# A change to a kernel

A Trainium2 kernel in Tile for eight cores. Each change is traced through the code before it is run; then its result is given, and at the end why.

## The inputs

From the reference program:

~~~python
D_MODEL = 2048
BATCH = 1
SEQ = 256
DEPTH = 1
ATTN_HEADS = 16
ATTN_HEAD_DIM = 128
ATTN_W = ATTN_HEADS * ATTN_HEAD_DIM
SSM_HEADS = 32
SSM_HEAD_DIM = 64
SSM_W = SSM_HEADS * SSM_HEAD_DIM
MIX_W = ATTN_W + SSM_W
SSM_GROUPS = 8
SSM_HEADS_PER_GROUP = SSM_HEADS // SSM_GROUPS
SSM_STATE = 128
CONV_WIDTH = 5
CONV_DIM = SSM_W + 2 * SSM_GROUPS * SSM_STATE
CHUNK = 128
IN_W = 3 * ATTN_W + SSM_W + CONV_DIM + 2 * SSM_HEADS
DILATED_PATTERNS = ((128, 1), (512, 4), (2048, 16))
BLK = 64
NUM_BUCKETS = 32
MAX_DISTANCE = 1024
NEG_INF = -1e30
D_FF = 4 * D_MODEL
EPS = 1e-6
kernel_name = "hybrid_dilated_attn_ssd_block"
_drawn_inputs = setup_float32
def setup_float32(seed: int = 0) -> dict:
    key = jax.random.key(0)
    ks = jax.random.split(key, 20)
    f32 = jnp.float32
    nrm = lambda k, shape, s: jax.random.normal(k, shape, f32) * s
    dt0 = jnp.exp(jax.random.uniform(ks[8], (DEPTH, 2, SSM_HEADS), f32,
                                     math.log(1e-3), math.log(1e-1)))
    return {
        "x": nrm(ks[0], (BATCH, SEQ, D_MODEL), 1.0),
        "norm_mix_g": 1.0 + nrm(ks[1], (DEPTH, D_MODEL), 0.02),
        "w_in": nrm(ks[2], (DEPTH, D_MODEL, IN_W), D_MODEL ** -0.5),
        "q_norm_g": 1.0 + nrm(ks[3], (DEPTH, ATTN_HEAD_DIM), 0.02),
        "k_norm_g": 1.0 + nrm(ks[4], (DEPTH, ATTN_HEAD_DIM), 0.02),
        "rel_bias": nrm(ks[5], (NUM_BUCKETS, ATTN_HEADS), 0.5),
        "conv_w": nrm(ks[6], (DEPTH, CONV_WIDTH, CONV_DIM), CONV_WIDTH ** -0.5),
        "conv_b": nrm(ks[7], (DEPTH, CONV_DIM), 0.01),
        "dt_bias": dt0 + jnp.log(-jnp.expm1(-dt0)),
        "a_log": jnp.log(jax.random.uniform(ks[9], (DEPTH, 2, SSM_HEADS), f32, 1.0, 16.0)),
        "d_skip": 1.0 + nrm(ks[10], (DEPTH, SSM_HEADS), 0.1),
        "ssd_norm_g": 1.0 + nrm(ks[11], (DEPTH, SSM_W), 0.02),
        "w_out": nrm(ks[12], (DEPTH, MIX_W, D_MODEL), MIX_W ** -0.5),
        "norm_mlp_g": 1.0 + nrm(ks[13], (DEPTH, D_MODEL), 0.02),
        "w_up": nrm(ks[14], (DEPTH, D_MODEL, D_FF), D_MODEL ** -0.5),
        "w_down": nrm(ks[15], (DEPTH, D_FF, D_MODEL), D_FF ** -0.5),
    }
def setup_float32(seed=0):
    import zlib
    import numpy as np
    out = dict(_drawn_inputs(seed))
    spreads = {}
    factors = {'norm_mix_g': 2.921,
     'q_norm_g': 8.0,
     'k_norm_g': 8.0,
     'conv_b': 5.512,
     'ssd_norm_g': 4.533,
     'norm_mlp_g': 3.404}
    for name, (base, spread) in spreads.items():
        noise = np.random.default_rng([zlib.crc32(name.encode()), seed]).standard_normal(out[name].shape)
        drawn = base * np.exp(spread * noise) if base else spread * noise
        out[name] = __import__('jax').numpy.asarray(drawn.astype(out[name].dtype))
    for name, factor in factors.items():
        out[name] = (out[name] * factor).astype(out[name].dtype)
    return out
def setup_inputs():
    return {k: jnp.asarray(v).astype(jnp.bfloat16) for k, v in setup_float32(0).items()}
~~~

## The kernel

This version passes the check below.

~~~python
import math
import numpy as np
import ml_dtypes
import concourse.bass as bass
import concourse.tile as tile
from concourse import mybir
BF = mybir.dt.bfloat16
F32 = mybir.dt.float32
AL = mybir.AluOpType
AF = mybir.ActivationFunctionType
AX = mybir.AxisListType
FR = mybir.dt.float32r
EPS = 1e-6
GROUPS = [list(range(8))]
def input_shard_spec():
    c = ("core_a", "core_b", "hbm")
    return {
        "rel_bias": (None, c),
        "dt_bias": (None, None, c),
        "a_log": (None, None, c),
        "d_skip": (None, c),
        "ssd_norm_g": (None, c),
        "norm_mlp_g": (None, c),
        "w_out": (None, None, c),
        "w_up": (None, None, c),
        "w_down": (None, None, c),
    }
def _consts():
    i = np.arange(128)
    eye = np.eye(128, dtype=np.float32)
    rev = eye[::-1]
    up = (i[:, None] <= i[None, :]).astype(np.float32)
    lo = (i[:, None] >= i[None, :]).astype(np.float32)
    one = np.ones((128, 128), np.float32)
    mats = [up, one, lo]
    big = np.concatenate(mats, axis=1).astype(ml_dtypes.bfloat16)
    eye = np.concatenate([eye, rev], axis=1)
    d = np.arange(512) - 255
    nb, max_exact = 16, 8
    n = np.abs(d)
    nf = np.maximum(n, 1).astype(np.float32)
    large = max_exact + (np.log(nf / np.float32(max_exact)) / np.float32(math.log(1024 / max_exact))
                         * np.float32(nb - max_exact)).astype(np.int32)
    large = np.minimum(large, nb - 1)
    bucket = (d > 0) * nb + np.where(n < max_exact, n, large)
    onehot = (np.arange(32)[:, None] == bucket[None, :]).astype(np.float32)
    mult = (n <= 64).astype(np.int64) + (d % 4 == 0) + (d % 16 == 0)
    logc = np.where(mult > 0, np.log(np.maximum(mult, 1)), -1e30).astype(np.float32)
    hi = logc.astype(ml_dtypes.bfloat16).astype(np.float32)
    lo_ = np.where(mult > 0, logc - hi, 0.0)
    onehot = np.concatenate([onehot, hi[None], lo_[None]]).astype(ml_dtypes.bfloat16)
    return eye.astype(ml_dtypes.bfloat16), big, onehot
def kernel(tc, ins, outs):
    nc = tc.nc
    eye_np, big_np, onehot_np = _consts()
    eye_d = nc.inline_tensor(eye_np, name="ceye")
    big_d = nc.inline_tensor(big_np, name="cbig")
    onehot_d = nc.inline_tensor(onehot_np, name="conehot")
    x, w_in = ins["x"], ins["w_in"]
    out = outs[0]
    with (
        tc.sbuf_pool(name="sb", bufs=1) as sb,
        tc.psum_pool(name="ps", bufs=8) as pp,
        tc.tile_pool(name="dr", bufs=1, space=bass.MemoryType.DRAM) as dr,
        tc.manual_schedule(engines={mybir.EngineType.PE}),
    ):
        def ps(name, dt=F32):
            return pp.tile([128, 512] if dt == F32 else [128, 1024], dt, name=name, tag="ps")
        def rsqrt(o, i, bias=0.0):
            nc.scalar.activation(o, i, AF.Ln, bias=bias)
            return nc.scalar.activation(o, o, AF.Exp, scale=-0.5)
        def dep(cls, inst, deps):
            for d in deps:
                tc.add_manual_dep(inst.ins, d.ins.name,
                                  mybir.DependencyInfo(cls, mybir.DependencyReason.DATA), reason="order")
            return inst
        def after(inst, *deps):
            return dep(mybir.DependencyClass.Sync, inst, deps)
        def behind(inst, *deps):
            return dep(mybir.DependencyClass.NoSync, inst, deps)
        nc.scalar.preload_act_table_set("natural_log_exp_and_others")
        eps = sb.tile([128, 1], F32, name="eps")
        nc.vector.memset(eps[:], EPS)
        warm = sb.tile([128, 512], BF, name="warm", tag="ysq")
        nc.vector.memset(warm[:], 0.0)
        xt = sb.tile([128, 2, 2048], BF, name="xt", tag="xt")
        def xload(q, g):
            q.dma_start(out=xt[:, :, g * 512:(g + 1) * 512],
                        in_=x[0, :, g * 512:(g + 1) * 512].rearrange("(t p) c -> p t c", p=128))
        xload(nc.sync, 0)
        xload(nc.sync, 1)
        eyes = sb.tile([128, 256], BF, name="eyes")
        nc.scalar.dma_start(out=eyes[:], in_=eye_d[:, :])
        ident, rev = eyes[:, 0:128], eyes[:, 128:256]
        grow = sb.tile([16, 128], BF, name="grow")
        nc.scalar.dma_start(out=grow[:], in_=ins["norm_mix_g"][0, :].rearrange("(r c) -> r c", c=128))
        xload(nc.scalar, 2)
        xload(nc.scalar, 3)
        relb = sb.tile([34, 2], BF, name="relb")
        nc.vector.memset(relb[32:34, :], 1.0)
        nc.scalar.dma_start(out=relb[0:32, :], in_=ins["rel_bias"][:, :])
        onehot = sb.tile([34, 512], BF, name="onehot", tag="oh")
        nc.scalar.dma_start(out=onehot[:], in_=onehot_d[:, :])
        pid = nc.sync.partition_id()
        pidg = nc.gpsimd.partition_id()
        wqk = sb.tile([128, 2, 16, 256], BF, name="wqk", tag="wqk")
        wq, wk = wqk[:, 0], wqk[:, 1]
        wct = sb.tile([128, 16, 512], BF, name="wc", tag="wc")
        wc = wct[:]
        wB = sb.tile([128, 2, 16, 256], BF, name="wB", tag="wB")
        wv, wz = wB[:, 0], wB[:, 1]
        wdt = sb.tile([128, 16, 8], BF, name="wdt")
        def wload(dst, start, n, i, kk=8):
            nc.sync.dma_start(
                out=dst[:, i * kk:(i + 1) * kk, :],
                in_=w_in[0, i * kk * 128:(i + 1) * kk * 128, bass.ds(start, n)].rearrange("(k p) c -> p k c", p=128))
        wload(wq, pid * 256, 256, 0, 4)
        wload(wq, pid * 256, 256, 1, 4)
        wload(wk, pid * 256 + 2048, 256, 0)
        wload(wq, pid * 256, 256, 1)
        wload(wk, pid * 256 + 2048, 256, 1)
        for i in range(2):
            wload(wc[:, :, 0:256], pid * 256 + 8192, 256, i)
        for d in range(2):
            nc.sync.dma_start(out=wdt[:, :, 4 * d:4 * d + 4],
                              in_=w_in[0, :, bass.ds(pid * 4 + 12288 + 32 * d, 4)].rearrange("(k p) c -> p k c", p=128))
        for i in range(2):
            wload(wc[:, :, 256:384], pid * 128 + 10240, 128, i)
            wload(wc[:, :, 384:512], pid * 128 + 11264, 128, i)
        prow = sb.tile([4, 128], BF, name="prow")
        nc.sync.dma_start(out=prow[0:2, :], in_=ins["norm_mlp_g"][0, :].rearrange("(r c) -> r c", c=128))
        nc.sync.dma_start(out=prow[2:4, :], in_=ins["ssd_norm_g"][0, :].rearrange("(r c) -> r c", c=128))
        dsk = sb.tile([128, 4], BF, name="dsk")
        nc.sync.dma_start(out=dsk[:], in_=ins["d_skip"][0:1, :].to_broadcast([128, 4]))
        for i in range(2):
            wload(wz, pid * 256 + 6144, 256, i)
        for i in range(2):
            wload(wv, pid * 256 + 4096, 256, i)
        crow = sb.tile([20, 128], BF, name="crow")
        for c in range(4):
            off = [0, 128, 2048, 3072][c]
            step = 256 if c < 2 else 128
            nc.gpsimd.dma_start(out=crow[c * 5:5 + c * 5, :],
                                in_=ins["conv_w"][0, :, bass.ds(pidg * step + off, 128)])
        dtb = sb.tile([128, 8], BF, name="dtb")
        nc.gpsimd.dma_start(out=dtb[:], in_=ins["dt_bias"][0:1].rearrange("o d h -> o (d h)").to_broadcast([128, 8]))
        alog = sb.tile([128, 8], BF, name="alog")
        nc.gpsimd.dma_start(out=alog[:], in_=ins["a_log"][0:1].rearrange("o d h -> o (d h)").to_broadcast([128, 8]))
        gqk = sb.tile([2, 128], BF, name="gqk")
        nc.gpsimd.dma_start(out=gqk[0:1, :], in_=ins["q_norm_g"][:, :])
        nc.gpsimd.dma_start(out=gqk[1:2, :], in_=ins["k_norm_g"][:, :])
        cst = sb.tile([128, 384], BF, name="cst")
        nc.gpsimd.dma_start(out=cst[:], in_=big_d[:, :])
        U, ones, L_ = [cst[:, i * 128:(i + 1) * 128] for i in range(3)]
        wo = sb.tile([128, 32, 256], BF, name="wo")
        for i in (2, 3, 0, 1):
            nc.sync.dma_start(out=wo[:, i * 8:(i + 1) * 8, :],
                              in_=ins["w_out"][0, i * 1024:(i + 1) * 1024, :].rearrange("(k p) c -> p k c", p=128))
        wu = sb.tile([128, 16, 1024], BF, name="wu")
        wuv = wu[:].rearrange("p (r c) n -> c p r n", c=2)
        wus = ins["w_up"][0].rearrange("(r c p) n -> c p r n", c=2, p=128)
        def load_up(c, i):
            return nc.sync.dma_start(out=wuv[c, :, i * 2:(i + 1) * 2, :], in_=wus[c, :, i * 2:(i + 1) * 2, :])
        for i in range(4):
            load_up(i // 4, i % 4)
        uplate = [lambda i=i: load_up(1, i) for i in range(4)]
        onesrow = sb.tile([1, 256], BF, name="onesrow")
        nc.vector.memset(onesrow[:], 0.5)
        o256 = sb.tile([128, 128], BF, name="o256")
        nc.vector.memset(o256[:], 1.0 / 256.0)
        onesr = sb.tile([128, 128], FR, name="onesr")
        nc.gpsimd.tensor_scalar(onesr[:], o256[:], 256.0, None, AL.mult)
        xp = sb.tile([128, 4, 260], BF, name="xp")
        nc.vector.memset(xp[:, :, 0:2], 0.0)
        nc.vector.memset(xp[:, :, 258:260], 0.0)
        wm_ps = ps("wm_ps")
        for i in range(8):
            nc.tensor.matmul(wm_ps[:], lhsT=warm[:, 0:128], rhs=warm[:], start=True, stop=True)
        gT_ps = ps("gT_ps", BF)
        nc.tensor.transpose(gT_ps[:, 0:16], grow[:], ident[0:16, 0:16])
        gT = sb.tile([128, 16], F32, name="gT")
        nc.vector.tensor_copy(gT[:], gT_ps[:, 0:16])
        hT = sb.tile([128, 16, 256], BF, name="hT")
        ha = hv = None
        def xtr(kg):
            nonlocal ha, hv
            tp = [ps(f"xT{kg}{e}", BF) for e in range(2)]
            for j in range(4):
                k = kg * 4 + j
                for t in range(2):
                    o = (j // 2) * 256 + t * 128
                    nc.tensor.transpose(tp[j % 2][:, o:o + 128], xt[:, t, k * 128:(k + 1) * 128], ident)
            for j in range(4):
                k = kg * 4 + j
                src = tp[j % 2][:, (j // 2) * 256:(j // 2) * 256 + 256]
                if j % 2 == 0:
                    hv = nc.vector.tensor_scalar(hT[:, k, :], src, gT[:, k:k + 1], None, AL.mult)
                else:
                    ha = nc.scalar.activation(hT[:, k, :], src, AF.Copy, scale=gT[:, k:k + 1])
        q_ps, k_ps = ps("q_ps"), ps("k_ps")
        def qkproj(o, w, k0):
            for k in range(k0, k0 + 8):
                for t in range(2):
                    nc.tensor.matmul(o[:, t * 256:(t + 1) * 256], lhsT=hT[:, k, t * 128:(t + 1) * 128], rhs=w[:, k, :],
                                     start=(k == 0 and t == 0), stop=(k == 15 and t == 1))
        xtr(0)
        xtr(1)
        qkproj(q_ps, wq, 0)
        xtr(2)
        xtr(3)
        qkproj(k_ps, wk, 0)
        rb_ps = ps("rb_ps")
        nc.tensor.matmul(rb_ps[0:2, :], lhsT=relb[:], rhs=onehot[:], start=True, stop=True)
        rbt = sb.tile([2, 512], FR, name="rbt", tag="zt")
        nc.vector.tensor_copy(rbt[:], rb_ps[0:2, :])
        rbd = dr.tile([2, 512], FR, name="rbd")
        nc.gpsimd.dma_start(out=rbd[:], in_=rbt[:])
        cbr = sb.tile([1, 512], BF, name="cbr")
        nc.gpsimd.dma_start(out=cbr[:, 256:384], in_=ins["conv_b"][0:1, bass.ds(pidg * 128 + 2048, 128)])
        nc.gpsimd.dma_start(out=cbr[:, 384:512], in_=ins["conv_b"][0:1, bass.ds(pidg * 128 + 3072, 128)])
        nc.gpsimd.dma_start(out=cbr[:, 0:256], in_=ins["conv_b"][0:1, bass.ds(pidg * 256, 256)])
        xown = sb.tile([128, 2, 256], BF, name="xown")
        xo = nc.gpsimd.dma_start(out=xown[:], in_=x[0, :, bass.ds(pidg * 256, 256)].rearrange("(t p) c -> p t c", p=128))
        revr = sb.tile([128, 128], FR, name="revr")
        nc.gpsimd.tensor_copy(revr[:], rev)
        identf = sb.tile([128, 128], F32, name="identf")
        nc.gpsimd.tensor_copy(identf[:], ident)
        cT_ps = ps("cT_ps", BF)
        nc.tensor.transpose(cT_ps[:, 0:20], crow[:], ident[0:20, 0:20])
        cT = sb.tile([128, 20], F32, name="cT")
        behind(nc.vector.tensor_copy(cT[:], cT_ps[:, 0:20]), hv)
        diagw = sb.tile([128, 20, 128], BF, name="diagw")
        for i in range(20):
            dgi = behind(nc.gpsimd.tensor_scalar(diagw[:, i, :], ident, cT[:, i:i + 1], 0.5, AL.mult, AL.mult), xo)
        R = sb.tile([128, 2, 384], FR, name="R", tag="R")
        src = rbd[:]
        win = bass.AP(tensor=src.tensor, offset=src.offset, ap=[[1, 128], [512, 2], [1, 384]])
        behind(nc.gpsimd.dma_start(out=R[:], in_=win), dgi)
        junk = sb.tile([128, 2, 2048], BF, name="junk", tag="M")
        ssx = sb.tile([128, 2], F32, name="ssx")
        behind(nc.scalar.activation(junk[:, 0], xt[:, 0, :], AF.Square, accum_out=ssx[:, 0:1]), ha)
        behind(nc.vector.scalar_tensor_tensor(junk[:, 1], xt[:, 1, :], 1.0, xt[:, 1, :], AL.mult, AL.mult, accum_out=ssx[:, 1:2]), hv)
        ms1 = sb.tile([128, 2], F32, name="ms1")
        nc.vector.tensor_scalar(ms1[:], ssx[:], 1.0 / 2048.0, EPS, AL.mult, AL.add)
        s1 = sb.tile([128, 2], F32, name="s1")
        rsqrt(s1[:], ms1[:])
        em1 = sb.tile([128, 2], F32, name="em1")
        nc.vector.tensor_scalar(em1[:], ms1[:], EPS, None, AL.mult)
        dg = sb.tile([128, 2, 128], FR, name="dg")
        for t in range(2):
            nc.vector.tensor_scalar(dg[:, t, :], ident, s1[:, t:t + 1], None, AL.mult)
        Abc = sb.tile([128, 8], F32, name="Abc")
        behind(nc.scalar.activation(Abc[:], alog[:], AF.Exp), ha)
        behind(nc.vector.tensor_scalar(Abc[:], Abc[:], -1.0, None, AL.mult), hv)
        qkproj(q_ps, wq, 8)
        qkproj(k_ps, wk, 8)
        dt_ps = ps("dt_ps")
        s1bc_ps = ps("s1bc_ps")
        nc.tensor.matmul(s1bc_ps[:, 0:256], lhsT=onesr[:], rhs=dg[:].rearrange("p a b -> p (a b)"), start=True, stop=True)
        s1bc = sb.tile([128, 256], F32, name="s1bc")
        nc.vector.tensor_copy(s1bc[:], s1bc_ps[:, 0:256])
        qn = sb.tile([128, 2, 4, 128], F32, name="qn", tag="E")
        sq = sb.tile([128, 2, 4, 128], BF, name="sq", tag="t4")
        ssq = sb.tile([128, 2, 4], F32, name="ssq")
        rs = sb.tile([128, 2, 4], F32, name="rs")
        for t in range(2):
            for i in range(2):
                o = t * 256 + i * 128
                nc.scalar.activation(sq[:, t, i, :], q_ps[:, o:o + 128], AF.Square, accum_out=ssq[:, t, i:i + 1])
                nc.scalar.activation(sq[:, t, 2 + i, :], k_ps[:, o:o + 128], AF.Square, accum_out=ssq[:, t, 2 + i:3 + i])
        nc.vector.scalar_tensor_tensor(rs[:], ssq[:], 1.0 / 128.0, em1[:].unsqueeze(2).to_broadcast([128, 2, 4]), AL.mult, AL.add)
        ri = rsqrt(rs[:].rearrange("p a b -> p (a b)"), rs[:].rearrange("p a b -> p (a b)"))
        for t in range(2):
            nc.vector.tensor_tensor(qn[:, t, 0:2, :], q_ps[:, t * 256:(t + 1) * 256].rearrange("p (a b) -> p a b", a=2),
                                    rs[:, t, 0:2].unsqueeze(2).to_broadcast([128, 2, 128]), AL.mult)
            for i in range(2):
                o = t * 256 + i * 128
                nc.scalar.activation(qn[:, t, 2 + i, :], k_ps[:, o:o + 128], AF.Copy, scale=rs[:, t, 2 + i:3 + i])
        pT = sb.tile([128, 4], F32, name="pT")
        MLPG, SSDG = 0, 2
        gqT = sb.tile([128, 2], F32, name="gqT")
        qg = sb.tile([128, 1], F32, name="qg")
        dskh = sb.tile([128, 2], F32, name="dskh")
        for hh in range(2):
            pr = slice(hh * 64, hh * 64 + 64)
            nc.gpsimd.tensor_copy(dskh[pr, :], dsk[pr, :].rearrange("p (c h) -> p h c", h=2)[:, hh])
        dgd = sb.tile([128, 2, 128], BF, name="dgd")
        for c in range(2):
            nc.gpsimd.tensor_scalar(dgd[:, c, :], ident, dskh[:, c:c + 1], None, AL.mult)
        xc = sb.tile([128, 4, 256], BF, name="xc")
        def silu(o, i, name):
            e = sb.tile([128, 512], F32, name=name, tag="th")
            ti = nc.scalar.activation(e[:], i, AF.Tanh)
            nc.vector.scalar_tensor_tensor(o, e[:], 1.0, i, AL.add, AL.mult)
            return ti
        def proj(g, mid=None):
            pj = ps(f"xbc_ps{g}")
            for cc in range(2):
                if cc and mid:
                    mid()
                c = g * 2 + cc
                for k in range(16):
                    nc.tensor.matmul(pj[:, cc * 256:(cc + 1) * 256], lhsT=wc[:, k, c * 128:(c + 1) * 128], rhs=hT[:, k, :],
                                     start=(k == 0), stop=(k == 15))
            nc.vector.tensor_tensor(xp[:, g * 2:g * 2 + 2, 2:258], pj[:].rearrange("p (a b) -> p a b", a=2),
                                    s1bc[:].unsqueeze(1).to_broadcast([128, 2, 256]), AL.mult)
        def conv(g):
            cv = ps(f"cv_ps{g}")
            for cc in range(2):
                c = g * 2 + cc
                o = cv[:, cc * 256:(cc + 1) * 256]
                nc.tensor.matmul(o, lhsT=cbr[:, c * 128:(c + 1) * 128], rhs=onesrow[:], start=True, stop=False)
                for j in range(5):
                    nc.tensor.matmul(o, lhsT=diagw[:, c * 5 + j, :], rhs=xp[:, c, j:j + 256], start=False, stop=(j == 4))
            silu(xc[:, g * 2:g * 2 + 2, :].rearrange("p a b -> p (a b)"), cv[:], f"e{g}")
        def dtproj():
            for t in range(2):
                for k in range(16):
                    nc.tensor.matmul(dt_ps[:, t * 8:t * 8 + 8], lhsT=hT[:, k, t * 128:(t + 1) * 128], rhs=wdt[:, k, :], start=(k == 0), stop=(k == 15))
        proj(0, dtproj)
        dtt = sb.tile([128, 2, 8], F32, name="dtt")
        for t in range(2):
            nc.vector.scalar_tensor_tensor(dtt[:, t, :], dt_ps[:, t * 8:t * 8 + 8], s1[:, t:t + 1], dtb[:], AL.mult, AL.add)
        dta = sb.tile([128, 2, 8], F32, name="dta")
        nc.vector.scalar_tensor_tensor(dta[:], dtt[:], -1.0, dtt[:], AL.mult, AL.max)
        nc.scalar.activation(dta[:], dta[:], AF.Exp, scale=-1.0)
        nc.scalar.activation(dta[:], dta[:], AF.Ln, bias=1.0)
        dt = sb.tile([128, 2, 8], F32, name="dt")
        nc.vector.scalar_tensor_tensor(dt[:], dtt[:], 0.0, dta[:], AL.max, AL.add)
        av = sb.tile([128, 2, 8], F32, name="av")
        ahl = sb.tile([128, 2, 2, 8], BF, name="ahl")
        nc.vector.tensor_tensor(av[:], dt[:], Abc[:].unsqueeze(1).to_broadcast([128, 2, 8]), AL.mult)
        nc.vector.tensor_copy(ahl[:, 0, :, :], av[:])
        nc.vector.tensor_tensor(ahl[:, 1, :, :], av[:], ahl[:, 0, :, :], AL.subtract)
        lnd = sb.tile([128, 2, 8], F32, name="lnd")
        nc.vector.tensor_scalar(lnd[:], dt[:], 1e-30, None, AL.max)
        li = nc.scalar.activation(lnd[:], lnd[:], AF.Ln)
        behind(nc.scalar.preload_act_table_set("exp_and_others"), li, ri)
        gq_ps = ps("gq_ps", BF)
        nc.tensor.transpose(gq_ps[:, 0:2], gqk[:], ident[0:2, 0:2])
        nc.vector.tensor_copy(gqT[:], gq_ps[:, 0:2])
        nc.vector.tensor_scalar(qg[:], gqT[:, 0:1], 1.0 / math.sqrt(128.0), None, AL.mult)
        cs_ps = ps("cs_ps")
        def cum(o, lt, t, c0):
            for hl in range(2):
                nc.tensor.matmul(o, lhsT=lt, rhs=ahl[:, hl, t, c0:c0 + 4], start=(hl == 0), stop=(hl == 1))
        for t in range(2):
            cum(cs_ps[:, t * 8:t * 8 + 4], U, t, 0)
            cum(cs_ps[:, t * 8 + 4:t * 8 + 8], L_, t, 4)
        cum(cs_ps[:, 16:20], ones, 0, 0)
        cum(cs_ps[:, 20:24], ones, 1, 4)
        bd = sb.tile([128, 2, 8], F32, name="bd")
        nc.vector.tensor_tensor(bd[:].rearrange("p a b -> p (a b)"), lnd[:].rearrange("p a b -> p (a b)"), cs_ps[:, 0:16], AL.subtract)
        ncs = sb.tile([128, 2, 8], F32, name="ncs")
        nc.vector.tensor_scalar(ncs[:].rearrange("p a b -> p (a b)"), cs_ps[:, 0:16], -1.0, None, AL.mult)
        bo = sb.tile([128, 2, 4], F32, name="bo")
        nc.vector.tensor_tensor(bo[:, 0, :], cs_ps[:, 16:20], bd[:, 0, 0:4], AL.add)
        nc.vector.tensor_tensor(bo[:, 1, :], cs_ps[:, 20:24], bd[:, 1, 4:8], AL.add)
        E = sb.tile([128, 2, 4, 256], BF, name="E")
        D = sb.tile([128, 2, 4, 128], F32, name="D", tag="t4")
        W = sb.tile([128, 2, 4, 128], BF, name="W")
        Wt = sb.tile([128, 4, 128], BF, name="Wt")
        for s in range(2):
            def wmul(o, m, d):
                nc.gpsimd.tensor_tensor(o, m.unsqueeze(1).to_broadcast([128, 4, 128]),
                                        dt[:, s, d * 4:d * 4 + 4].unsqueeze(2).to_broadcast([128, 4, 128]), AL.mult)
            wmul(W[:, s], U, 0)
            wmul(Wt[:], L_, 1)
            nc.gpsimd.tensor_tensor(W[:, s], W[:, s], Wt[:], AL.add)
        dec = {}
        def decay(t, d):
            o = dec[t, d] = ps(f"dec{t}{d}")
            for h in range(4):
                for hl in range(2):
                    nc.tensor.matmul(o[:, h * 128:(h + 1) * 128], lhsT=ahl[:, hl, t, d * 4 + h:d * 4 + h + 1].to_broadcast([128, 128]),
                                     rhs=L_ if d else U, start=(hl == 0), stop=(hl == 1))
        def expo(s):
            lb = 1 - s
            for h in range(4):
                eo = nc.scalar.activation(E[:, s, h, lb * 128:(lb + 1) * 128], dec[lb, s][:, h * 128:(h + 1) * 128], AF.Exp, bias=bo[:, s, h:h + 1])
            return eo
        def expd(t):
            t1 = sb.tile([128, 4, 128], F32, name=f"t1{t}", tag="t1d")
            for h in range(4):
                hb = slice(h * 128, h * 128 + 128)
                nc.scalar.activation(t1[:, h, :], dec[t, 1][:, hb], AF.Identity, bias=ncs[:, t, 4 + h:5 + h])
                nc.vector.scalar_tensor_tensor(D[:, t, h, :], dec[t, 0][:, hb], ncs[:, t, h:h + 1], t1[:, h, :], AL.add, AL.min)
            nc.scalar.activation(E[:, t, :, t * 128:(t + 1) * 128], D[:, t], AF.Exp)
            nc.gpsimd.tensor_tensor(E[:, t, :, t * 128:(t + 1) * 128], E[:, t, :, t * 128:(t + 1) * 128], W[:, t], AL.mult)
        for t, d in ((0, 0), (0, 1), (1, 0), (1, 1)):
            decay(t, d)
        conv(0)
        expd(0)
        expd(1)
        expo(0)
        eo = expo(1)
        proj(1)
        z_ps = ps("z_ps")
        def zproj(c):
            for k in range(16):
                nc.tensor.matmul(z_ps[:, c * 256:(c + 1) * 256], lhsT=wz[:, k, c * 128:(c + 1) * 128], rhs=hT[:, k, :],
                                 start=(k == 0), stop=(k == 15))
        zproj(0)
        pT_ps = ps("pT_ps", BF)
        nc.tensor.transpose(pT_ps[:, 0:4], prow[:], ident[0:4, 0:4])
        nc.vector.tensor_copy(pT[:], pT_ps[:, 0:4])
        conv(1)
        xs_ps = ps("xs_ps", BF)
        for s in range(2):
            for c in range(2):
                nc.tensor.transpose(xs_ps[:, s * 256 + c * 128:s * 256 + c * 128 + 128], xc[:, c, s * 128:(s + 1) * 128], ident)
        xs = sb.tile([128, 2, 256], BF, name="xs", tag="xs")
        nc.vector.tensor_copy(xs[:].rearrange("p a b -> p (a b)"), xs_ps[:, 0:512])
        zproj(1)
        z = sb.tile([128, 2, 256], F32, name="z", tag="z")
        zf = z[:].rearrange("p a b -> p (a b)")
        nc.vector.scalar_tensor_tensor(z[:], z_ps[:].rearrange("p (a b) -> p a b", a=2), 0.5,
                                       s1bc[:].unsqueeze(1).to_broadcast([128, 2, 256]), AL.mult, AL.mult)
        ez = sb.tile([128, 512], F32, name="ez", tag="th")
        zi = nc.scalar.activation(ez[:], zf, AF.Tanh)
        late = sb.tile([128, 16, 256], BF, name="late", tag="wc")
        M = late[:, 0:8, :].rearrange("p (s h) l -> p s h l", s=2)
        cb_ps = ps("cb_ps")
        cbs = sb.tile([128, 2, 256], BF, name="cbs")
        for s in range(2):
            nc.tensor.matmul(cb_ps[:, s * 256:(s + 1) * 256], lhsT=xc[:, 2, s * 128:(s + 1) * 128], rhs=xc[:, 3, :], start=True, stop=True)
        ci = nc.scalar.activation(cbs[:].rearrange("p a b -> p (a b)"), cb_ps[:], AF.Copy)
        qkT = sb.tile([128, 4, 256], FR, name="qkT", tag="t1")
        for g in range(2):
            qkT_ps = ps(f"qkT_ps{g}")
            for i in range(2):
                for t in range(2):
                    nc.tensor.transpose(qkT_ps[:, i * 256 + t * 128:i * 256 + t * 128 + 128], qn[:, t, g * 2 + i, :], identf[:])
            o = qkT[:, g * 2:g * 2 + 2, :].rearrange("p a b -> p (a b)")
            if g == 0:
                qe = nc.scalar.activation(o, qkT_ps[:], AF.Copy, scale=qg[:])
            else:
                qe = nc.scalar.activation(o, qkT_ps[:], AF.Copy, scale=gqT[:, 1:2])
            behind(qe, eo, zi, ci)
        pre6 = behind(nc.scalar.preload_act_table_set("natural_log_exp_and_others"), zi, ci, qe)
        for s in range(2):
            nc.vector.tensor_tensor(M[:, s], E[:, s], cbs[:, s, :].unsqueeze(1).to_broadcast([128, 4, 256]), AL.mult)
        nc.vector.scalar_tensor_tensor(zf, ez[:], 1.0, zf, AL.add, AL.mult)
        v_ps = ps("v_ps")
        vv = sb.tile([128, 2, 256], BF, name="vv")
        def vproj(t, k0=0, k1=16):
            for k in range(k0, k1):
                nc.tensor.matmul(v_ps[:, t * 256:(t + 1) * 256], lhsT=hT[:, k, t * 128:(t + 1) * 128], rhs=wv[:, k, :],
                                 start=(k == 0), stop=(k == 15))
        vproj(0, 0, 8)
        y_ps = ps("y_ps")
        for h in range(4):
            o = y_ps[(h % 2) * 64:(h % 2) * 64 + 64, (h // 2) * 256:(h // 2) * 256 + 256]
            for s in range(2):
                nc.tensor.matmul(o, lhsT=xs[:, s, h * 64:(h + 1) * 64], rhs=M[:, s, h, :], start=(s == 0), stop=False)
            nc.tensor.matmul(o, lhsT=dgd[:, h // 2, (h % 2) * 64:(h % 2) * 64 + 64], rhs=xc[:, h // 2, :], start=False, stop=True)
        y = sb.tile([128, 2, 256], F32, name="y", tag="y")
        nc.vector.tensor_tensor(y[:].rearrange("p a b -> p (a b)"), y_ps[:], zf, AL.mult)
        ysq = sb.tile([128, 2, 256], BF, name="ysq", tag="ysq")
        behind(nc.scalar.activation(ysq[:], y[:], AF.Square), pre6)
        yn_ps = ps("yn_ps")
        rst = sb.tile([128, 256], F32, name="rst")
        mixS = sb.tile([128, 512], BF, name="mixS")
        gA = sb.tile([128, 8, 512], BF, name="gA")
        gS = sb.tile([128, 8, 512], BF, name="gS")
        gX = [sb.tile([128, 8, 256], BF, name=f"gX{c}") for c in range(2)]
        gQ = sb.tile([128, 8, 2], F32, name="gQ")
        gH01 = sb.tile([128, 2, 8, 512], BF, name="gH01", tag="wqk")
        gH2 = sb.tile([128, 8, 512], BF, name="gH2", tag="xt")
        gH3 = sb.tile([128, 8, 512], BF, name="gH3", tag="M")
        gH = [gH01[:, 0], gH01[:, 1], gH2[:], gH3[:]]
        half = [slice(0, 256), slice(256, 512)]
        gO = [gA[:, :, half[t]] for t in range(2)]
        shared = [gA[:], gS[:], gX[0][:], gX[1][:], gQ[:], gH01[:], gH2[:], gH3[:]]
        with tc.collective(replica_groups=GROUPS, shared_outs=shared, sems=15) as cc:
            used = iter(range(15))
            def gather(dst, src):
                i = next(used)
                inc = cc.remote_dma_broadcast_einops(dst, src, remote_sem=cc.sems[i], repeat="R p f -> S p R f")
                cc.wait_inc(cc.sems[i], inc, acquire=[dst])
            P = sb.tile([128, 2, 2, 256], BF, name="P", tag="P")
            nmx = sb.tile([128, 4], F32, name="nmx")
            den = sb.tile([128, 4], F32, name="den")
            rden = sb.tile([128, 4], F32, name="rden")
            vproj(0, 8, 16)
            s_pss = [ps(f"s_ps{h}") for h in range(2)]
            for h in range(2):
                s_ps = s_pss[h]
                for qb in range(2):
                    o = s_ps[:, qb * 256:(qb + 1) * 256]
                    nc.tensor.matmul(o, lhsT=qkT[:, h, qb * 128:(qb + 1) * 128], rhs=qkT[:, 2 + h, :], start=True, stop=False)
                    ro = 128 - qb * 128
                    nc.tensor.matmul(o, lhsT=revr[:], rhs=R[:, h, ro:ro + 256], start=False, stop=True)
            for c in range(2):
                nc.tensor.matmul(yn_ps[:, 0:256], lhsT=o256[:], rhs=ysq[:, c, :], start=(c == 0), stop=(c == 1))
            ri2 = rsqrt(rst[:], yn_ps[:, 0:256], eps[:])
            for c in range(2):
                nc.vector.scalar_tensor_tensor(mixS[:, half[c]], y[:, c, :], pT[:, SSDG + c:SSDG + 1 + c], rst[:], AL.mult, AL.mult)
                for q in ((half[1],) if c else (slice(0, 128), slice(128, 256))):
                    gather(gS[:, :, q], mixS[:, q])
            vproj(1)
            for h in range(2):
                s_ps = s_pss[h]
                nc.vector.tensor_reduce(nmx[:, h * 2:h * 2 + 2], s_ps[:].rearrange("p (a b) -> p a b", a=2), AX.X, AL.max, negate=True)
                for qb in range(2):
                    i = h * 2 + qb
                    pe = nc.scalar.activation(P[:, h, qb, :], s_ps[:, qb * 256:(qb + 1) * 256], AF.Exp, bias=nmx[:, i:i + 1], accum_out=den[:, i:i + 1])
                    behind(pe, ri2)
                nc.vector.reciprocal(rden[:, h * 2:h * 2 + 2], den[:, h * 2:h * 2 + 2])
                for qb in range(2):
                    i = h * 2 + qb
                    nc.vector.tensor_scalar(P[:, h, qb, :], P[:, h, qb, :], rden[:, i:i + 1], None, AL.mult)
            PT = sb.tile([128, 2, 2, 256], BF, name="PT")
            wk_ps = ps("wk_ps")
            def keep_warm(n):
                for _ in range(n):
                    nc.tensor.matmul(wk_ps[:, 0:384], lhsT=ident, rhs=cst[:], start=True, stop=True)
            keep_warm(4)
            for h in range(2):
                pt_ps = ps(f"pt_ps{h}", BF)
                for kb in range(2):
                    for qb in range(2):
                        o = kb * 256 + qb * 128
                        nc.tensor.transpose(pt_ps[:, o:o + 128], P[:, h, qb, kb * 128:(kb + 1) * 128], ident)
                nc.vector.tensor_copy(PT[:, h].rearrange("p a b -> p (a b)"), pt_ps[:, 0:512])
                if h == 0:
                    keep_warm(4)
            for t in range(2):
                nc.scalar.activation(vv[:, t, :], v_ps[:, t * 256:(t + 1) * 256], AF.Copy, scale=s1[:, t:t + 1])
            o_ps = ps("o_ps")
            mixA = sb.tile([128, 512], BF, name="mixA")
            def pv(h):
                for kb in range(2):
                    nc.tensor.matmul(o_ps[:, half[h]], lhsT=vv[:, kb, h * 128:(h + 1) * 128], rhs=PT[:, h, kb, :],
                                     start=(kb == 0), stop=(kb == 1))
                ma = nc.scalar.activation(mixA[:, half[h]], o_ps[:, half[h]], AF.Copy)
                gather(gA[:, :, half[h]], mixA[:, half[h]])
                return ma
            x2_ps = [ps(f"x2_ps{c}") for c in range(2)]
            def xinit(c):
                for t in range(2):
                    nc.tensor.matmul(x2_ps[c][:, t * 128:(t + 1) * 128], lhsT=xown[:, t, c * 128:(c + 1) * 128], rhs=ident, start=(t == 0), stop=False)
            xinit(0)
            xinit(1)
            pv(0)
            wd01 = sb.tile([128, 2, 2, 8, 256], BF, name="wd01", tag="wB")
            wd = [wd01[:, 0], wd01[:, 1]]
            wds = ins["w_down"][0].rearrange("(r i m p) n -> i m p r n", r=8, i=4, m=2)
            def load_down(i, m):
                return nc.sync.dma_start(out=wd[i][:, m], in_=wds[i, m])
            def outp(c, w0, g, hh, last=False):
                for r in range(8):
                    nc.tensor.matmul(x2_ps[c][:, 0:256], lhsT=wo[:, w0 + r * 2 + hh, c * 128:(c + 1) * 128], rhs=g[:, r, half[hh]],
                                     start=False, stop=(last and r == 7))
            def outs0(c, t):
                q = slice(t * 128, t * 128 + 128)
                for r in range(8):
                    nc.tensor.matmul(x2_ps[c][:, q], lhsT=wo[:, 16 + r * 2, c * 128:(c + 1) * 128], rhs=gS[:, r, q], start=False, stop=False)
            outs0(0, 0)
            outs0(1, 0)
            ma = pv(1)
            for w in uplate[:2]:
                after(w(), ma)
            outs0(0, 1)
            outs0(1, 1)
            x2T = sb.tile([128, 2, 256], BF, name="x2T")
            x2g = sb.tile([128, 2, 256], BF, name="x2g")
            x2s = sb.tile([128, 2, 256], BF, name="x2s")
            for c in range(2):
                outp(c, 16, gS, 1)
                outp(c, 0, gA, 0)
                outp(c, 0, gA, 1, last=True)
                o = x2_ps[c][:, 0:256]
                xg = nc.vector.tensor_scalar(x2g[:, c, :], o, pT[:, MLPG + c:MLPG + 1 + c], None, AL.mult)
                gather(gX[c][:], x2g[:, c, :])
                if c == 0:
                    after(uplate[2](), xg)
                nc.scalar.activation(x2s[:, c, :], o, AF.Square)
                nc.vector.tensor_copy(x2T[:, c, :], o)
            wd23 = sb.tile([128, 2, 2, 8, 256], BF, name="wd23", tag="wo")
            wd += [wd23[:, 0], wd23[:, 1]]
            after(uplate[3](), xg)
            for i, m in ((0, 0), (0, 1), (1, 0), (1, 1), (2, 0), (2, 1)):
                after(load_down(i, m), xg)
            act = late[:, 8:16, :]
            up_ps = [ps(f"up_ps{i}") for i in range(4)]
            def upmm(c, r, m):
                kt = r * 2 + c
                nc.tensor.matmul(up_ps[m // 2][:, (m % 2) * 256:(m % 2) * 256 + 256], lhsT=wu[:, kt, m * 128:(m + 1) * 128],
                                 rhs=gX[c][:, r, :], start=(kt == 0 and m % 2 == 0), stop=(kt == 15 and m % 2 == 1))
            for r in range(8):
                for m in range(8):
                    upmm(0, r, m)
                if r == 3:
                    sx_ps = ps("sx_ps")
                    for t in range(2):
                        for c in range(2):
                            nc.tensor.matmul(sx_ps[:, t:t + 1], lhsT=x2s[:, c, t * 128:(t + 1) * 128], rhs=ones[:, 0:1], start=(c == 0), stop=(c == 1))
                    sxo = sb.tile([128, 2], F32, name="sxo")
                    nc.vector.tensor_copy(sxo[:], sx_ps[:, 0:2])
                    xk_ps = ps("xk_ps", BF)
                    for t in range(2):
                        for c in range(2):
                            nc.tensor.transpose(xk_ps[:, t * 256 + c * 128:t * 256 + c * 128 + 128], x2T[:, c, t * 128:(t + 1) * 128], ident)
                    x2k = sb.tile([128, 2, 256], BF, name="x2k", tag="oh")
                    nc.scalar.activation(x2k[:].rearrange("p a b -> p (a b)"), xk_ps[:, 0:512], AF.Copy)
            for i in range(4):
                for r in range(8):
                    for mm in range(2):
                        upmm(1, r, i * 2 + mm)
                rl = sb.tile([128, 512], F32, name=f"rl{i}", tag="z" if i % 2 else "th")
                nc.scalar.activation(rl[:], up_ps[i][:], AF.Relu)
                av_ = act[:, i * 2:i * 2 + 2, :].rearrange("p a b -> p (a b)")
                ai = nc.vector.scalar_tensor_tensor(av_, up_ps[i][:], 0.0, rl[:], AL.max, AL.mult)
                gather(gH[i], av_)
                if i == 0:
                    gather(gQ[:], sxo[:])
                if i == 1:
                    for m in range(2):
                        after(load_down(3, m), ai)
            ssum = sb.tile([128, 2], F32, name="ssum")
            nc.vector.tensor_reduce(ssum[:], gQ[:].rearrange("p r t -> p t r"), AX.X, AL.add)
            s2 = sb.tile([128, 2], F32, name="s2")
            nc.vector.tensor_scalar(ssum[:], ssum[:], 1.0 / 2048.0, EPS, AL.mult, AL.add)
            nc.vector.reciprocal(s2[:], ssum[:])
            dn_ps = [ps(f"dn_ps{t}") for t in range(2)]
            dn_b = ps("dn_b")
            def dn(t, c0, c1):
                return dn_b[:, c0:c1] if t == 1 and c0 == 128 else dn_ps[t][:, c0:c1]
            def down(i, t, r0=0, r1=8, cols=((0, 256),)):
                for r in range(r0, r1):
                    for m in range(2):
                        for c0, c1 in cols:
                            nc.tensor.matmul(dn(t, c0, c1), lhsT=gH[i][:, r, m * 256 + t * 128:m * 256 + t * 128 + 128], rhs=wd[i][:, m, r, c0:c1],
                                             start=(i == 0 and r == 0 and m == 0), stop=(i == 3 and r == 7 and m == 1))
            def final(t, c0, c1):
                fo = sb.tile([128, c1 - c0], BF, name=f"fo{t}{c0}")
                fi = nc.vector.scalar_tensor_tensor(fo[:], dn(t, c0, c1), s2[:, t:t + 1], x2k[:, t, c0:c1], AL.mult, AL.add)
                gather(gO[t][:, :, c0:c1], fo[:])
                return fi
            def store(t):
                return nc.sync.dma_start(out=out[0, t * 128:(t + 1) * 128, :].rearrange("p (r f) -> p r f", r=8), in_=gO[t])
            two = ((0, 128), (128, 256))
            down(0, 0)
            down(0, 1, cols=two)
            down(1, 0)
            down(1, 1, cols=two)
            down(2, 0)
            down(2, 1, 0, 4, cols=two)
            down(3, 0)
            final(0, 0, 256)
            down(2, 1, 4, 8, cols=two)
            down(3, 1, cols=two[:1])
            final(1, 0, 128)
            down(3, 1, cols=two[1:])
            last = final(1, 128, 256)
            after(store(0), last)
            store(1)
~~~

## The check

Each version is built for the chip and then run in the instruction-level simulator with its race detector on. The run must end, and the outputs must be finite and agree with the reference within bounds. A version can fail by a data race, a semaphore race, a deadlock, NaN or inf, wrong values, a read of memory that it has not written, or a refusal by the build. The simulator fills memory that was never written with NaN and refuses most reads of bytes that still belong to an earlier tile. Tile gives a tile its slot at its first write; tiles of one tag take their slots in the order in which the code first writes them, while other ready work may be reordered; a deadlock over slots is found when the kernel is built.

## Change 1, to the kernel above

~~~diff
--- before.py
+++ after.py
@@ -156,11 +156,11 @@
         for i in (2, 3, 0, 1):
             nc.sync.dma_start(out=wo[:, i * 8:(i + 1) * 8, :],
                               in_=ins["w_out"][0, i * 1024:(i + 1) * 1024, :].rearrange("(k p) c -> p k c", p=128))
-        wu = sb.tile([128, 16, 1024], BF, name="wu")
-        wuv = wu[:].rearrange("p (r c) n -> c p r n", c=2)
+        wu0 = sb.tile([128, 8, 1024], BF, name="wu0")
+        wuc = [wu0]
         wus = ins["w_up"][0].rearrange("(r c p) n -> c p r n", c=2, p=128)
         def load_up(c, i):
-            return nc.sync.dma_start(out=wuv[c, :, i * 2:(i + 1) * 2, :], in_=wus[c, :, i * 2:(i + 1) * 2, :])
+            return nc.sync.dma_start(out=wuc[c][:, i * 2:(i + 1) * 2, :], in_=wus[c, :, i * 2:(i + 1) * 2, :])
         for i in range(4):
             load_up(i // 4, i % 4)
         uplate = [lambda i=i: load_up(1, i) for i in range(4)]
@@ -259,7 +259,7 @@
         nc.tensor.matmul(s1bc_ps[:, 0:256], lhsT=onesr[:], rhs=dg[:].rearrange("p a b -> p (a b)"), start=True, stop=True)
         s1bc = sb.tile([128, 256], F32, name="s1bc")
         nc.vector.tensor_copy(s1bc[:], s1bc_ps[:, 0:256])
-        qn = sb.tile([128, 2, 4, 128], F32, name="qn", tag="E")
+        qn = sb.tile([128, 2, 4, 128], F32, name="qn", tag="wu1")
         sq = sb.tile([128, 2, 4, 128], BF, name="sq", tag="t4")
         ssq = sb.tile([128, 2, 4], F32, name="ssq")
         rs = sb.tile([128, 2, 4], F32, name="rs")
@@ -312,7 +312,7 @@
                 nc.tensor.matmul(o, lhsT=cbr[:, c * 128:(c + 1) * 128], rhs=onesrow[:], start=True, stop=False)
                 for j in range(5):
                     nc.tensor.matmul(o, lhsT=diagw[:, c * 5 + j, :], rhs=xp[:, c, j:j + 256], start=False, stop=(j == 4))
-            silu(xc[:, g * 2:g * 2 + 2, :].rearrange("p a b -> p (a b)"), cv[:], f"e{g}")
+            return silu(xc[:, g * 2:g * 2 + 2, :].rearrange("p a b -> p (a b)"), cv[:], f"e{g}")
         def dtproj():
             for t in range(2):
                 for k in range(16):
@@ -404,7 +404,7 @@
         pT_ps = ps("pT_ps", BF)
         nc.tensor.transpose(pT_ps[:, 0:4], prow[:], ident[0:4, 0:4])
         nc.vector.tensor_copy(pT[:], pT_ps[:, 0:4])
-        conv(1)
+        behind(conv(1), eo)
         xs_ps = ps("xs_ps", BF)
         for s in range(2):
             for c in range(2):
@@ -559,6 +559,7 @@
             outs0(0, 0)
             outs0(1, 0)
             ma = pv(1)
+            wuc.append(sb.tile([128, 8, 1024], BF, name="wu1", tag="wu1"))
             for w in uplate[:2]:
                 after(w(), ma)
             outs0(0, 1)
@@ -586,7 +587,7 @@
             up_ps = [ps(f"up_ps{i}") for i in range(4)]
             def upmm(c, r, m):
                 kt = r * 2 + c
-                nc.tensor.matmul(up_ps[m // 2][:, (m % 2) * 256:(m % 2) * 256 + 256], lhsT=wu[:, kt, m * 128:(m + 1) * 128],
+                nc.tensor.matmul(up_ps[m // 2][:, (m % 2) * 256:(m % 2) * 256 + 256], lhsT=wuc[c][:, r, m * 128:(m + 1) * 128],
                                  rhs=gX[c][:, r, :], start=(kt == 0 and m % 2 == 0), stop=(kt == 15 and m % 2 == 1))
             for r in range(8):
                 for m in range(8):
~~~

### Trace

1. The hunks in order.
 - Hunk 1: `wu` [128, 16, 1024] and its view `wuv` go. `wu0` [128, 8, 1024] and the list `wuc = [wu0]` come, and `load_up` writes `wuc[c][:, i * 2:(i + 1) * 2, :]`.
 - Hunk 2: `qn` moves from tag "E" to tag "wu1".
 - Hunk 3: `conv` returns the result of `silu`.
 - Hunk 4: `behind(conv(1), eo)` adds a NoSync edge.
 - Hunk 5: `wu1` [128, 8, 1024], tag "wu1", is appended to `wuc` after `ma = pv(1)`.
 - Hunk 6: `upmm` takes `lhsT` from `wuc[c][:, r, ...]` in place of `wu[:, kt, ...]`.

2. Index map of the weights. Source: `"(r c p) n -> c p r n", c=2, p=128` on a 2048-row shard gives r = 8 and n = 1024. `wus[c, :, i*2:(i+1)*2, :]` is [128, 2, 1024], and the destination slice of `wuc[c]` is [128, 2, 1024] as well. Before, row block (r, c) sat at `wu` index r*2+c and `upmm` read kt = r*2+c. Now it sits in tile c at index r.
 - `upmm(0,0,0)`: `wu0[:, 0, 0:128]`, rows 0–127; formerly kt = 0.
 - `upmm(1,3,5)`: `wu1[:, 3, 640:768]`, source block r = 3, c = 1, rows 896–1023; formerly kt = 7, the same rows.
 - `upmm(1,7,7)`: `wu1[:, 7, 896:1024]`; formerly kt = 15.
 The flags still use kt: start at kt 0 and even m, stop at kt 15 and odd m. The values are the same.

3. Does every load find its tile? The early loop calls `load_up(i // 4, i % 4)` for i = 0..3, so c is 0 each time and only `wuc[0]` is indexed. The lambdas in `uplate` call `load_up(1, i)`, which needs `wuc[1]`; they look it up when called. The first call is `for w in uplate[:2]: after(w(), ma)`, one line below the append. `uplate[2]` is called in the c = 0 trip of the x2 loop and `uplate[3]` after it. Together the four fill r = 0..7 of `wu1`, and the c = 0 four fill `wu0`. All bytes that `upmm` reads are written under these names. No reader of `wu` or `wuv` is left: both were used only in `load_up` and `upmm`.

4. Space, in bytes per partition. Before: `wu` 16*1024*2 = 32768, and tag "E" max(`qn` 2*4*128*4 = 4096, `E` 2*4*256*2 = 4096) = 4096, together 36864. After: `wu0` 16384, tag "wu1" max(4096, 16384) = 16384, tag "E" 4096 for `E` alone, together 36864. The total is unchanged. A tag whose first tile is smaller than a later one is sized to the larger, as tag "t4" already does with `sq` 2048 and `D` 4096.

5. Slot handover in "wu1". `qn` is written by the vector multiplies and the scalar copies after `rs`. Its last readers are the transposes `nc.tensor.transpose(qkT_ps[...], qn[:, t, g * 2 + i, :], identf[:])`. Could a load into `wu1` land on `qn` while these still read? The first write of `wu1` is the `uplate[0]` DMA; it takes the slot after the release of `qn`, which depends on all accessors. In PE order the transposes come before the score matmuls, `pv(0)` and `pv(1)`, and the DMA also carries a Sync dependency on `ma`, whose input comes from the `pv(1)` matmuls. The Trainium skill states that matmuls start and complete in program order. So the slot is free when the load is issued, on both counts.

6. Can that handover wedge the sync queue? The first late load waits for `ma` and for the `qn` release. Neither the transposes nor `pv(1)` needs anything that sync issues later: `wo`, `wv` and `wz` are queued before it. The load also precedes `load_down` and the stores, as before. No cycle.

7. `E` now owns its slot. Formerly its first write waited for the `qkT` transposes; which order relied on that wait? The writers of `E` are `expo` and `expd`: in `expo` scalar Exp from `dec` banks; in `expd` scalar Exp from `D`, then `nc.gpsimd.tensor_tensor(E..., W[:, t], AL.mult)`. The reader is the `M` multiply, tracked as a read after writes. `expd` also uses `t1` (tag "t1d"), `D` (tag "t4", after `sq`) and `ncs`. Each is ordered by its own tile. The gpsimd operands `E` and `W` are SBUF. `E` gets written sooner, and the two `dec` banks that `expo` reads are freed sooner, which lowers pressure on the 8 slots of tag "ps".

8. Table sets. Might the earlier Exps run under a wrong table? `expd` needs `ncs`, from `cs_ps`, from `ahl`, from `dt`, which follows the Ln of `dta`. The active set is then natural_log_exp_and_others or, past `behind(... , li, ri)`, exp_and_others. The Trainium skill lists exp in both, and cheap functions such as copy and identity in every set. Tanh of `e1` comes before `cb_ps`, hence before `ci` and the `pre6` load, through the data chain `xc` to `cb_ps`. Nothing here needs a function of the other set.

9. The new edge. `silu` returns `ti`, the Tanh activation; `conv` now hands it out, so `behind(conv(1), eo)` has an instruction with `.ins`. `eo` is the last Exp of `expo(1)`, defined above as `eo = expo(1)`. Both are on the scalar engine, so a NoSync edge is enforced by the queue. Is there a cycle? `eo` needs the `dec[0, 1]` matmuls, `bo` and the slot of `E`. `bo` comes from `cs_ps` and `lnd`. The decay matmuls precede `conv(0)` on PE, so nothing in `conv(1)` feeds `eo`. Under the old tags this edge would have closed a loop: `E` waiting for `qn`, `qn` for transposes behind `conv(1)` and `cb_ps` on PE, and `cb_ps` for `xc`. With `qn` out of tag "E" the loop is open.

10. PSUM slots around that edge. While `cv_ps1` waits for `ti` behind `eo`, the held banks are at most four `dec`, `z_ps` and `cv_ps1`, plus `pT_ps` or `xs_ps` briefly. `eo` and the other readers of `dec` can proceed without further PE work, so the banks drain. `e1` takes the "th" slot from `e0`, released by the vector step of `conv(0)`, which does not depend on `eo`.

11. Weighing. The riskiest new access is the `uplate[0]` DMA into the bytes that held `qn`; the release of `qn` and `after(w(), ma)` close it. The next is the edge from `eo` to the second Tanh, which is acyclic because `E` no longer shares with `qn`. Sizes, indices and operands agree. The forecast is that the version passes.

Verdict before the run: it passes the check (chance of passing: 93 in 100).

### Result

The version passed the check.

## Why change 1 passed

A near version deadlocked:

~~~text
concourse.bass_interp.DeadlockException: Deadlock detected!
Tile E_526 (needed by I-614, InstActivation from kernel.py::380) is waiting for a slot of tag 'E' (without tag= or offset=, a tile's tag is its name) of pool 'sb' (bufs=1); all of that tag's slots are held by qn_387.
If the tiles on a line above must be live at the same time, raise bufs= for their tag or give some of them another tag.
Core 0, ins I-598, InstTensorTensor from kernel.py::389 deadlocked waiting for instruction I-597, InstActivation from kernel.py::388 to complete in instruction I-598
[cut]
~~~

From that version to this one:

~~~diff
--- before.py
+++ after.py
@@ -157,9 +157,9 @@
             nc.sync.dma_start(out=wo[:, i * 8:(i + 1) * 8, :],
                               in_=ins["w_out"][0, i * 1024:(i + 1) * 1024, :].rearrange("(k p) c -> p k c", p=128))
-        wu = sb.tile([128, 16, 1024], BF, name="wu")
-        wuv = wu[:].rearrange("p (r c) n -> c p r n", c=2)
+        wu0 = sb.tile([128, 8, 1024], BF, name="wu0")
+        wuc = [wu0]
         wus = ins["w_up"][0].rearrange("(r c p) n -> c p r n", c=2, p=128)
         def load_up(c, i):
-            return nc.sync.dma_start(out=wuv[c, :, i * 2:(i + 1) * 2, :], in_=wus[c, :, i * 2:(i + 1) * 2, :])
+            return nc.sync.dma_start(out=wuc[c][:, i * 2:(i + 1) * 2, :], in_=wus[c, :, i * 2:(i + 1) * 2, :])
         for i in range(4):
             load_up(i // 4, i % 4)
@@ -260,5 +260,5 @@
         s1bc = sb.tile([128, 256], F32, name="s1bc")
         nc.vector.tensor_copy(s1bc[:], s1bc_ps[:, 0:256])
-        qn = sb.tile([128, 2, 4, 128], F32, name="qn", tag="E")
+        qn = sb.tile([128, 2, 4, 128], F32, name="qn", tag="wu1")
         sq = sb.tile([128, 2, 4, 128], BF, name="sq", tag="t4")
         ssq = sb.tile([128, 2, 4], F32, name="ssq")
@@ -560,4 +560,5 @@
             outs0(1, 0)
             ma = pv(1)
+            wuc.append(sb.tile([128, 8, 1024], BF, name="wu1", tag="wu1"))
             for w in uplate[:2]:
                 after(w(), ma)
@@ -587,5 +588,5 @@
             def upmm(c, r, m):
                 kt = r * 2 + c
-                nc.tensor.matmul(up_ps[m // 2][:, (m % 2) * 256:(m % 2) * 256 + 256], lhsT=wu[:, kt, m * 128:(m + 1) * 128],
+                nc.tensor.matmul(up_ps[m // 2][:, (m % 2) * 256:(m % 2) * 256 + 256], lhsT=wuc[c][:, r, m * 128:(m + 1) * 128],
                                  rhs=gX[c][:, r, :], start=(kt == 0 and m % 2 == 0), stop=(kt == 15 and m % 2 == 1))
             for r in range(8):
~~~

The place that could most easily have broken is `behind(conv(1), eo)`. It puts the second `conv` Tanh behind `eo`, the last Exp that writes `E`. `E` is safe to wait for only if its slot can be had before `conv(1)` finishes. The line that keeps it right is `qn = sb.tile([128, 2, 4, 128], F32, name="qn", tag="wu1")`: `E` is then alone in tag 'E'.

The near version has the edge but leaves `qn` in tag 'E'. Its message says that `E_526` waits for a slot of tag 'E' and that all of them are held by `qn_387`. `qn` is released after the `qkT_ps` transposes. On the tensor engine, whose order is the written one under `manual_schedule`, these stand after the `cb_ps` matmuls, which read `xc[:, 2]` and `xc[:, 3]`, written by `conv(1)`. With the edge, that Tanh waits for `eo`, `eo` for the slot, and the slot for the transposes: a cycle. The message names the slot and its holder; the rest of the cycle is read from the code.

The later tenant of the new tag, `wu1`, is first written by `uplate[0]`, after the release of `qn` and after `ma`. The rule, a slot per tag with `bufs=1`, comes from the message and the code.

The trace in hindsight. The forecast was right. Step 9 decided it: it derives the loop whose slot and holder the near version's message names, and sees that the new tag opens it. Steps 2 and 4 recount correctly: 36864 bytes before and after.

Step 10 does not prove its bound "at most four `dec`, `z_ps` and `cv_ps1`, plus `pT_ps` or `xs_ps` briefly". `v_ps` and `y_ps` come later, but `dt_ps`, `cs_ps`, `q_ps` and `k_ps` also precede it, and the step does not show their release. The pass settles that the banks suffice.

Step 5's handover is settled for the simulator only. Whether the simulator checks step 8's table order is not shown, and no run on a chip is shown.

To carry over. When an added order edge puts an instruction behind the writer of a tile, check which tile holds that tag's slot with `bufs=1`, and whether its last readers need the instruction now held back.
